# A change to a kernel

A Trainium2 kernel in raw Bass. Each change is traced through the code before it is run; then its result is given, and at the end why.

## The inputs

From the reference program:

~~~python
D_MODEL = 2048
BATCH = 1
SEQ = 128
DEPTH = 2
DEC_BATCH = 1
DEC_SEQ = 128
PAST_LEN = 128
GRID_W = 64
ROPE_THETA = 10000.0
Q_BLOCK = 128
EPS = 1e-6
HEAD_DIM = 128
N_EVEN = (DEPTH + 1) // 2
N_ODD = DEPTH // 2
DA_HEADS = 8
DA_SUB = HEAD_DIM // 2
GQ_HEADS = 8
GQ_KV_HEADS = 2
GQ_REP = GQ_HEADS // GQ_KV_HEADS
ML_HEADS = 8
ML_DK = 128
ML_DV = 128
ML_CHUNK = 64
ML_CONV = 3
MLA_HEADS = 8
MLA_Q_RANK = 512
MLA_KV_RANK = 256
MLA_NOPE = 128
MLA_ROPE = 64
MLA_V = 128
D_FF = 5632
FFN_CONV = 3
EVEN_WIDTHS = (DA_HEADS * HEAD_DIM, DA_HEADS * HEAD_DIM, DA_HEADS * HEAD_DIM,
               GQ_HEADS * HEAD_DIM, GQ_KV_HEADS * HEAD_DIM, GQ_KV_HEADS * HEAD_DIM)
ODD_WIDTHS = (ML_HEADS * ML_DK, ML_HEADS * ML_DK, ML_HEADS * ML_DV, ML_HEADS * ML_DV,
              4 * ML_HEADS, MLA_Q_RANK, MLA_KV_RANK, MLA_ROPE)
EVEN_IN = sum(EVEN_WIDTHS)
ODD_IN = sum(ODD_WIDTHS)
EVEN_MIX = DA_HEADS * HEAD_DIM + GQ_HEADS * HEAD_DIM
~~~

The reference program's inputs, by name, type and shape:

~~~text
x_prompt: float32 [1, 128, 2048]
x_sample: float32 [1, 128, 2048]
cache_da_k: float32 [1, 1, 8, 2, 128, 64]
cache_da_v: float32 [1, 1, 8, 128, 128]
cache_gq_k: float32 [1, 1, 2, 128, 128]
cache_gq_v: float32 [1, 1, 2, 128, 128]
cache_mla_ckv: float32 [1, 1, 128, 256]
cache_mla_kpe: float32 [1, 1, 128, 64]
state_ml_C: float32 [1, 1, 2, 8, 128, 128]
state_ml_n: float32 [1, 1, 2, 8, 128]
state_ml_m: float32 [1, 1, 2, 8]
c: float32 [1, 2048]
c_ctx: float32 [2048]
norm1_g: float32 [2, 2048]
norm2_g: float32 [2, 2048]
w_mod: float32 [2, 2048, 12288]
b_mod: float32 [2, 12288]
even_w_in: float32 [1, 2048, 4608]
even_w_out: float32 [1, 2048, 2048]
da_lambda: float32 [1, 4, 64]
da_subln_g: float32 [1, 128]
gq_q_norm_g: float32 [1, 128]
gq_k_norm_g: float32 [1, 128]
odd_w_in: float32 [1, 2048, 4960]
odd_w_out: float32 [1, 2048, 2048]
ml_conv_w: float32 [1, 3, 2048]
ml_conv_b: float32 [1, 2048]
ml_gate_b: float32 [1, 32]
ml_norm_g: float32 [1, 128]
mla_q_norm_g: float32 [1, 512]
mla_w_uq: float32 [1, 512, 1536]
mla_kv_norm_g: float32 [1, 256]
mla_w_ukv: float32 [1, 256, 2048]
ffn_w_up: float32 [2, 2048, 11264]
ffn_conv_w: float32 [2, 3, 11264]
ffn_conv_b: float32 [2, 11264]
ffn_w_down: float32 [2, 5632, 2048]
final_norm_g: float32 [2048]
~~~

## The kernel

This version passes the check below. Parts that the changes do not touch are left out, as marked.

~~~python
from contextlib import ExitStack
import concourse.bass as bass
import numpy as np
from concourse import mybir
F32 = mybir.dt.float32
F32R = mybir.dt.float32r
ALU = mybir.AluOpType
ACT = mybir.ActivationFunctionType
X_AXIS = mybir.AxisListType.X
P = 128
D = 2048
KD = D // P
T = 128
NT = 2 * T
DEPTH = 2
GRID_W = 64
EPS = 1e-6
HEADS = 8
KV_HEADS = 2
SUB = 64
Q_RANK, KV_RANK = 512, 256
NOPE = 128
D_FF = 5632
KF = D_FF // P
EVEN_TILES = 36
LAM_INIT = 0.8 - 0.6
MASKED = -1.0e30
RAW = 8
SPLIT = 4
CHUNKS = 2
SLABW = 512
GROUP = SLABW // P
# ... lines 33 to 39 stand in the diff
C_SEL = 1280
C_SUM = 1408
C_COLUMN = 1410
NCONST = 1441
QUAD = 32
# ... lines 45 to 83 left out
PCOL = {}
# ... lines 85 to 88 left out
NPAR = _at
# ... lines 90 to 127 left out
        self.sem, self.base = sem, 0
    def at(self, n):
        return self.base + n
    def advance(self, n):
        self.base += n
def wait(eng, sem, value):
    if not isinstance(value, int) or value > 0:
        eng.wait_ge(sem, value)
class Phase:
    def __init__(self, load, iters, groups, per_group, mods=0, iter0=0, by_halves=True):
        self.load, self.iters, self.groups, self.per_group, self.mods, self.iter0 = \
# ... lines 139 to 149 left out
        self.own_at = [s for s, slab in enumerate(self.seq) if slab[0] == "own"]
# ... lines 151 to 156 left out
        self.before = [("own", 0)] * RAW
# ... lines 158 to 166 left out
    def group(self, i, g):
        return self.group0 + i * self.groups + g
    def half(self, i, g):
        return self.half0 + i * self.groups + g
    def mod_group(self, i, j):
        return self.mod0 + i * self.mods + j
    def loads_of(self, slot):
        return (self.slabs - slot + RAW - 1) // RAW if self.slabs > slot else 0
    def first_bank(self, g):
        return 2 * ((self.group0 + g) % 2)
# ... lines 177 to 179 left out
    for n, ph in enumerate(phases):
        ph.own0, ph.group0, ph.mod0, ph.half0 = own, group, mod, half
        ph.slot0, ph.before = list(held), list(last)
# ... lines 183 to 192 left out
        ph.next = phases[n + 1] if n + 1 < len(phases) else None
# ... lines 194 to 203 left out
def over(ap, n):
    return ap.unsqueeze(len(ap.shape)).broadcast_to([*ap.shape, n])
def trunk(nc, ins, outs):
    ctx = ExitStack()
    with ctx:
        def sb(name, shape, dt=F32, scope=ctx):
            return scope.enter_context(nc.sbuf_tensor(name, shape, dt))
        def tally(name):
            return Tally(ctx.enter_context(nc.semaphore(name)))
        raw = sb("raw", [P, RAW, CHUNKS, SLABW])
# ... lines 214 to 216 left out
        const = sb("const", [P, NCONST])
        par = sb("par", [P, NPAR])
        mod = sb("mod", [P, DEPTH, 6 * KD, 2])
        norm_gain = sb("norm_gain", [P, DEPTH, 2, KD, 2])
# ... lines 221 to 226 stand in the diff
        ident = const[:, C_IDENT:C_IDENT + P]
        ones = const[:, C_ONES:C_ONES + P]
        landed = [tally(f"landed{s}") for s in range(RAW)]
        hi_done = tally("hi_done")
        lo_done = tally("lo_done")
        slab_used = tally("slab_used")
        mod_used = tally("mod_used")
        half_ready = tally("half_ready")
# ... lines 235 to 240 stand in the diff
        tap = [tally(f"tap{n}") for n in range(3)]
        silu_done = tally("silu_done")
        act_done = tally("act_done")
# ... lines 244 to 249 left out
        pool_step = tally("pool_step")
# ... lines 251 to 271 left out
        ph = {
            "mod": Phase(None, 4, 0, 0, mods=2),
            "even_in": Phase(plain(ins["even_w_in"], 0, 2), 4, 2, KS, mods=2),
            "even_in_end": Phase(plain(ins["even_w_in"], 8, 1), 1, 1, KS),
            ("out", 0): Phase(plain(ins["even_w_out"], 0, 2), 2, 2, KS, mods=2),
            ("up", 0): Phase(plain(ins["ffn_w_up0"], 0, 2), 2, 2, KS, mods=2),
# ... lines 278 to 323 left out
        def slab_landed(f, i, s):
            slot = s % RAW
            return landed[slot].sem, 16 * (f.slot0[slot] + i * f.loads_of(slot) + s // RAW + 1)
        def split_hi(act, f, i, o):
            q, s = f.own(i, o), f.own_at[o]
            act.wait_ge(*slab_landed(f, i, s))
            wait(act, slab_used.sem, q - SPLIT + 1)
            act.activation(w_hi[:, o % SPLIT], raw[:, s % RAW], ACT.Copy).then_inc(hi_done.sem, 1)
        def split_lo(dve, f, i, o):
            q, s = f.own(i, o), f.own_at[o]
            dve.wait_ge(hi_done.sem, q + 1)
# ... lines 335 to 347 stand in the diff
                    elif not last:
                        due = f, i + 1, ahead - owns
                    else:
                        due = f.next, 0, ahead - owns
                    if due[0] is not None:
                        split(eng, *due)
                        if also:
                            also(eng, *due)
            rolled(eng, f.iters, body)
            if not owns:
                for o in range(SPLIT):
                    split(eng, f.next, 0, o)
            return left_over(f, places)
# ... lines 361 to 364 left out
        def run_pieces(f, places, i, s, first, left=()):
# ... lines 366 to 377 left out
        def product_stream(pe, f, slab_products, left):
            places = placed(f, [], [None] * 3 + [lambda i, j: turn_mod(pe, f, i, j)])
            def body(i, first, last):
                for s, (kind, g, k) in enumerate(f.seq):
# ... lines 382 to 384 left out
                    else:
                        o = f.own_at.index(s)
                        pe.wait_ge(lo_done.sem, f.own(i, o) + 1)
                        if k == 0:
                            out = 2 * (f.group(i, g) - 1)
                            wait(pe, summed.sem, out - 1 if f.by_halves else out)
# ... lines 391 to 395 left out
                    run_pieces(f, places, i, s, first, left)
            rolled(pe, f.iters, body)
# ... lines 398 to 421 stand in the diff
            dve.wait_ge(rows_turned.sem, f.mod_group(i, j) + 1)
# ... lines 423 to 429 stand in the diff
        def tile_region(first_bank, t, rows=P):
            return banks[0:rows, first_bank + t // 2, NT * (t % 2):NT * (t % 2) + NT]
        def three_products(pe, made, hi, lo, x_hi, x_lo, start, stop, t):
# ... lines 433 to 436 left out
        def tile_products(pe, slot, first_bank, moving, start, stop, out):
            for t in range(GROUP):
                made = tile_region(first_bank, t)
# ... lines 440 to 453 left out
        with ExitStack() as scope:
# ... lines 455 to 457 left out
            first = ph[order[0]]
            with nc.Block() as block:
                @block.sync
                def _(sp):
                    sp.dma_start(par[:], ins["params"]).then_inc(small_in.sem, 16)
                    sp_first(sp, first)
                @block.gpsimd
# ... lines 465 to 470 stand in the diff
                    act.dma_start(lam_rows[:], ins["da_lambda"].rearrange("a b c -> a (b c)")
                                  .broadcast_to([P, 4 * SUB])).then_inc(lam_in.sem, 16)
# ... lines 473 to 482 left out
                def _(dve):
# ... lines 484 to 495 left out
                    dve.tensor_scalar(lam[:], lam[:], LAM_INIT, None, ALU.add).then_inc(dve_step.sem, 1)
# ... lines 497 to 499 left out
                    pe.wait_ge(act_step.sem, 1)
            small_in.advance(16)
# ... lines 502 to 563 stand in the diff
                    act.activation(xs[:, 4 * b:4 * b + 4, 0:NT], src[:, 4 * b:4 * b + 4], ACT.Copy).then_inc(A.sem, 1)
            def on_dve(dve):
                for b in range(4):
                    dve.wait_ge(A.sem, A.at(1 + b))
                    dve.tensor_tensor(xs[:, 4 * b:4 * b + 4, NT:2 * NT], src[:, 4 * b:4 * b + 4],
                                      xs[:, 4 * b:4 * b + 4, 0:NT].bitcast(F32), ALU.subtract).then_inc(V.sem, 1)
            return dict(act=on_act, dve=on_dve, steps=(4, 4, 0),
                        ready=lambda pe, k: pe.wait_ge(V.sem, V.at(1 + CHUNKS * k // 4)))
        def project(phases, operands, act_pieces, dve_pieces, moving=(None, None, None, None), products=None,
                    before=None):
# ... lines 574 to 590 left out
            with nc.Block() as block:
# ... lines 592 to 597 left out
                def _(act):
                    ahead("act", act)
                    left = []
                    for n, f in enumerate(phases):
# ... lines 602 to 608 stand in the diff
                def _(dve):
                    ahead("dve", dve)
                    left = []
                    for n, f in enumerate(phases):
# ... lines 613 to 619 stand in the diff
                def _(pe):
                    ahead("pe", pe)
                    left = []
                    for n, f in enumerate(phases):
                        own = products and products[n]
                        if own:
                            left = product_stream(pe, f, lambda i, s, g, k, f=f, own=own: own(pe, f, i, s, g, k), left)
                        else:
                            left = split_products(pe, f, operands[n], lambda i, o, f=f: ready(pe, f, i, o), left)
                    for _, call in left:
# ... lines 630 to 635 stand in the diff
            return banks[0:rows, f.first_bank(g) + n, :].rearrange("p (t n) -> p t n", t=2)
        def products_done(eng, f, i, g, n):
            if n == 0:
                eng.wait_ge(half_ready.sem, f.half(i, g) + 1)
            else:
                eng.wait_ge(slab_used.sem, group_used(f, i, g))
        def copy_out(dst, first=0):
            def piece(act, f, i, g):
                tile0 = first + GROUP * (i * f.groups + g)
                for n in range(2):
                    products_done(act, f, i, g, n)
# ... lines 647 to 668 stand in the diff
                for n in range(2):
                    products_done(act, f, i, g, n)
                    act.activation(u[:, 2 * n:2 * n + 2], half_made(f, g, n), ACT.Copy
                                   ).then_inc(summed.sem, 1)
            def middle(act, f, i, g):
                act.wait_ge(summed.sem, 2 * f.group(i, g) + 2)
                y_free(act, f, i, g)
                for t in range(GROUP):
                    mid = act.activation(y[:, g % 2, t], u[:, t], ACT.Identity, bias=bias(f, i, g, t),
                                         scale=weight(f, i, g, 1, t))
                mid.then_inc(tap[0].sem, 1)
            def neighbour(which):
                to, frm = ((1, 0), None, (0, 1))[which]
                before, after = (tap[0], tap[1]) if which == 0 else (tap[1], tap[2])
                def piece(dve, f, i, g):
                    dve.wait_ge(before.sem, before.at(count(f, i, g) + 1))
                    for t in range(GROUP):
                        yt = y[:, g % 2, t].rearrange("p (s n) -> p s n", s=2)[:, :, to:to + T - 1]
                        ut = u[:, t].rearrange("p (s n) -> p s n", s=2)[:, :, frm:frm + T - 1]
                        added = dve.scalar_tensor_tensor(yt, ut, weight(f, i, g, which, t), yt, ALU.mult, ALU.add)
# ... lines 689 to 702 stand in the diff
                bias_col = PCOL["ffn_conv_b"] + l * 2 * KF
                def column(base):
                    return lambda f, i, g, t: par[:, tiles_at(base + g * KF + t + GROUP * (i + f.iter0), 1)]
                def weight(f, i, g, which, t):
                    return column(conv_col + which * 2 * KF)(f, i, g, t)
                def y_free(act, f, i, g):
                    wait(act, act_done.sem, act_done.at(i + f.iter0))
                def silu(act, f, i, g):
                    if g == 0:
                        act.wait_ge(tap[2].sem, tap[2].at(f.group(i, g) - ups[0].group0 + 1))
                        act.activation(y[:, 0], y[:, 0], ACT.Silu).then_inc(silu_done.sem, 1)
                def multiply(dve, f, i, g):
                    if g == 1:
                        dve.wait_ge(tap[2].sem, tap[2].at(f.group(i, g) - ups[0].group0 + 1))
                        dve.wait_ge(silu_done.sem, silu_done.at(i + f.iter0 + 1))
                        dve.tensor_tensor(acts[:, tiles_at(GROUP * (i + f.iter0), GROUP), :], y[:, 0], y[:, 1], ALU.mult
                                          ).then_inc(act_done.sem, 1)
# ... lines 720 to 725 left out
                def moving_hi(act, f, i, s):
                    if s < f.per_group and isinstance(i, int) and i == 0:
                        act.wait_ge(act_done.sem, act_done.at(chunk0(s) // GROUP + 1))
                    act.activation(xs[:, slot_of(s), 0:NT], acts[:, chunk0(s):chunk0(s) + CHUNKS], ACT.Copy
                                   ).then_inc(mov_hi.sem, 1)
                def moving_lo(dve, f, i, s):
                    dve.wait_ge(mov_hi.sem, mov_hi.at(i * f.slabs + s + 1))
# ... lines 733 to 761 stand in the diff
            sq = flat[:, 0:n * NT].rearrange("p (n t) -> p n t", n=n)
            rows = P if together else n
# ... lines 764 to 969 left out
                            act.activation(w, w, ACT.Exp, scale=k["scale"]).then_inc(exped.sem, 1)
# ... lines 971 to 994 left out
        def even_layer(l):
            with ExitStack() as outer:
                mix = sb("mix0", [P, 2 * HEADS, NT], scope=outer)
                with ExitStack() as scope:
                    qkv = sb("qkv", [P, EVEN_TILES, NT], scope=scope)
                    kv_cache = sb("kv_cache", [P, 2, 10, P], scope=scope)
                    def load_cache(sp):
                        sp.dma_start(kv_cache[:, 0], ins["k_cache"]).then_inc(small_in.sem, 16)
# ... lines 1003 to 1015 stand in the diff
                        work = sb("work0", [P, 10, NT], scope=inner)
                        feature_rms(qkv[:, QB:KB + KV_HEADS], work,
                                    [(slice(0, HEADS), par[:, PCOL["gq_q_norm_g"]:PCOL["gq_q_norm_g"] + 1], 1.0),
# ... lines 1019 to 1072 left out
        VM, OM, QD, KV, PE_T = 0, 8, 16, 20, 22
        def mlstm(kq, prj, gates, mix):
            R = 2 * HEADS
            NEG_M, Z, A_, EM, WG = range(5)
            with ExitStack() as scope:
# ... lines 1078 to 1081 left out
                qa = sb("qa", [P, R, T], scope=scope)
# ... lines 1083 to 1088 left out
                with ExitStack() as inner:
                    gs, ex, lf, bs = (qa[0:R, a:b] for a, b in ((0, 4), (4, 6), (6, 8), (8, 10)))
# ... lines 1091 to 1097 stand in the diff
                    with nc.Block() as block:
                        @block.sync
                        def _(sp):
                            sp.dma_start(c0[:], ins["state"]).then_inc(small_in.sem, 16)
                            sp.wait_ge(V.sem, V.at(9))
                            sp.dma_start(outs["new_ml_m"], ms[0:HEADS, :, T - 1],
                                         allow_slow_non_contiguous=True).then_inc(stored.sem, 16)
# ... lines 1105 to 1111 stand in the diff
                            dve.tensor_scalar(gates[:], gates[:], gate_b[:], None, ALU.add).then_inc(V.sem, 1)
                            dve.tensor_scalar(kq[:, 0:HEADS], kq[:, 0:HEADS], P ** -0.5, None, ALU.mult)
                            dve.wait_ge(E.sem, E.at(1))
# ... lines 1115 to 1119 left out
                            dve.tensor_scalar(lf, f_rows, 0.0, None, ALU.min).then_inc(V.sem, 1)
                            dve.wait_ge(A.sem, A.at(2))
                            dve.wait_ge(V.sem, V.at(4))
                            dve.tensor_tensor(lf, lf, ex, ALU.subtract).then_inc(V.sem, 1)
# ... lines 1124 to 1130 stand in the diff
                            dve.wait_ge(V.sem, V.at(7))
                            for d in range(2):
                                sn = dve.tensor_tensor_scan(mm_[:, d], zz[:, d], zz[:, d], m0[:, d:d + 1],
                                                            ALU.max, ALU.max)
                            sn.then_inc(V.sem, 1)
                            dve.wait_ge(V.sem, V.at(8))
                            dve.tensor_tensor(ms[:], bs, mm_[:], ALU.add).then_inc(V.sem, 1)
# ... lines 1138 to 1341 left out
        def latent_attention(prj, mix):
            KEYS = 3 * T
            with ExitStack() as scope:
# ... lines 1345 to 1349 left out
                with ExitStack() as inner:
# ... lines 1351 to 1419 left out
                    def ukv_keys(act, f, i, g):
                        act.wait_ge(slab_used.sem, group_used(f, i, g))
                        act.activation(kn[:, 4 * g:4 * g + 4], banks[:, 0:4, 0:KEYS], ACT.Copy).then_inc(part_copied.sem, 2)
                    def ukv_values(dve, f, i, g):
                        dve.wait_ge(part_copied.sem, 2 * g + 2)
                        dve.tensor_copy(vt[:, :, 4 * g:4 * g + 4], banks[:, 4:7, :].rearrange("p t (h n) -> p t h n", h=4)
                                        ).then_inc(summed.sem, 2)
# ... lines 1427 to 1433 stand in the diff
                    def one(pe, h, out):
                        tok = slice(T * stream, T * stream + T)
# ... lines 1436 to 1445 left out
        def odd_layer(l):
            with ExitStack() as outer:
                mix = sb("mix1", [P, 2 * HEADS, NT], scope=outer)
                with ExitStack() as scope:
                    prj = sb("prj", [P, 23, NT], scope=scope)
                    gates = sb("gates", [4 * HEADS, NT], scope=scope)
                    with ExitStack() as rec:
# ... lines 1453 to 1460 stand in the diff
                            def column(base):
                                return lambda f, i, g, t: par[:, tiles_at(base + GROUP * (i * f.groups + g) + t, 1)]
# ... lines 1463 to 1466 left out
                            def y_free(act, f, i, g):
                                wait(act, silu_done.sem, silu_done.at(count(f, i, g) - 1))
# ... lines 1469 to 1483 left out
                            def tail_copy(act, f, i, g):
# ... lines 1485 to 1490 left out
                                else:
                                    act.activation(prj[:, QD + 3:QD + 5], half_made(f, g, 0), ACT.Copy)
                                    act.activation(prj[:, QD + 5], half_made(f, g, 1)[:, 0], ACT.Copy)
                                    act.activation(prj[0:SUB, PE_T], half_made(f, g, 1, SUB)[:, 1], ACT.Copy
                                                   ).then_inc(summed.sem, 2)
                            act_pieces, dve_pieces = convolution(u, y, weight, column(PCOL["ml_conv_b"]), count,
                                                                 y_free)
                            project([fq, ph["odd_vo"], ph["odd_tail"]],
                                    [lambda s, k: xs[:, CHUNKS * k:CHUNKS * k + CHUNKS]] * 3,
# ... lines 1500 to 1509 stand in the diff
            ffn(l)
# ... lines 1511 to 1556 stand in the diff
          "odd_w_out", "ml_conv_w", "ml_conv_b", "ml_gate_b", "ml_norm_g", "mla_q_norm_g", "mla_w_uq",
          "mla_kv_norm_g", "mla_w_ukv", "ffn_w_up", "ffn_conv_w", "ffn_conv_b", "ffn_w_down", "final_norm_g")
# ... lines 1559 to 1561 left out
def returned(r):
# ... lines 1563 to 1565 left out
    made = (y[0], y[1], da_k[None, None], r["new_da_v"].transpose(1, 0, 2)[None, None],
# ... lines 1567 to 1584 left out
~~~

## The check

Each version is built for the chip and then run in the instruction-level simulator with its race detector on. The run must end, and the outputs must be finite and agree with the reference within bounds. A version can fail by a data race, a semaphore race, a deadlock, NaN or inf, wrong values, a read of memory that it has not written, or a refusal by the build. The simulator fills memory that was never written with NaN and refuses most reads of bytes that still belong to an earlier tile.

## Change 1, to the kernel above

~~~diff
--- before.py
+++ after.py
@@ -33,7 +33,7 @@
 MOD_SLABS = KD // CHUNKS
 BATCH = 4
 MOD_GROUPS = 6 * D // SLABW
-MOD_ROWS, MOD_COLS = 4, 6
+MOD_BANK, SPREAD_BANK, SUM_BANK = 4, 6, 7
 C_IDENT, C_ONES, C_ROT_SUB, C_ROT_HD = 0, 128, 256, 384
 C_COS_SUB, C_SIN_SUB, C_COS_HD, C_SIN_HD = 512, 640, 768, 896
 C_MASK = 1024
@@ -221,6 +221,9 @@
         cond = sb("cond", [P, KD, QUAD])
         mod_rows = sb("mod_rows", [P, 2, SLABW])
         lam = sb("lam", [P, 1])
+        sums = sb("sums", [P, NT])
+        rt = sb("rt", [P, 2])
+        spare = sb("spare", [P, 1])
         gate_b = sb("gate_b", [4 * HEADS, 1])
         m0 = sb("m0", [2 * HEADS, 2])
         banks = ctx.enter_context(nc.psum_tensor("banks", [P, 8, 512], F32))
@@ -235,6 +238,18 @@
         part_copied = tally("part_copied")
         summed = tally("summed")
         resid = tally("resid")
+        squared = tally("squared")
+        paired = tally("paired")
+        folded = tally("folded")
+        norm_summed = tally("norm_summed")
+        norm_mean = tally("norm_mean")
+        norm_root = tally("norm_root")
+        norm_inv = tally("norm_inv")
+        norm_spread = tally("norm_spread")
+        normed = tally("normed")
+        modulated = tally("modulated")
+        xs_hi = tally("xs_hi")
+        xs_lo = tally("xs_lo")
         rows_out = tally("rows_out")
         rows_turned = tally("rows_turned")
         mod_done = tally("mod_done")
@@ -335,13 +350,15 @@
             wait(dve, slab_used.sem, q - SPLIT + 1)
             dve.tensor_tensor(w_lo[:, o % SPLIT], raw[:, s % RAW], w_hi[:, o % SPLIT].bitcast(F32),
                               ALU.subtract).then_inc(lo_done.sem, 1)
-        def split_stream(eng, f, split, places, also=None, left=()):
+        def split_stream(eng, f, split, places, also=None, left=(), beside=None):
             owns = len(f.own_at)
             def body(i, first, last):
                 for s, (kind, g, k) in enumerate(f.seq):
                     run_pieces(f, places, i, s, first, left)
                     if kind == "mod":
                         continue
+                    if beside and first:
+                        beside(eng, f.own_at.index(s))
                     ahead = f.own_at.index(s) + SPLIT
                     if ahead < owns:
                         due = f, i, ahead
@@ -398,24 +415,23 @@
             return left_over(f, places)
         def mod_products(pe, f, i, s, j, k):
             if k == 0:
-                wait(pe, rows_out.sem, f.mod_group(i, j) - 1)
+                wait(pe, mod_done.sem, f.mod_group(i, j) - 1)
             for c in range(CHUNKS):
                 n = CHUNKS * k + c
                 quad = QUAD * (n % QUADS)
-                mm = pe.matmul(banks[quad:quad + QUAD, MOD_ROWS + j % 2, :], cond[:, n, :], raw[:, s % RAW, c, :],
+                mm = pe.matmul(banks[quad:quad + QUAD, MOD_BANK + j % 2, :], cond[:, n, :], raw[:, s % RAW, c, :],
                                start=n < QUADS, stop=n >= KD - QUADS)
             return mm
         def copy_mod_rows(act, f, i, j):
             n = f.mod_group(i, j)
             act.wait_ge(mod_used.sem, f.mod_slab(i, MOD_SLABS * j + MOD_SLABS - 1) + 1)
             wait(act, rows_turned.sem, n - 1)
-            act.activation(mod_rows[:, j % 2, :], banks[:, MOD_ROWS + j % 2, :], ACT.Copy).then_inc(rows_out.sem, 1)
+            act.activation(mod_rows[:, j % 2, :], banks[:, MOD_BANK + j % 2, :], ACT.Copy).then_inc(rows_out.sem, 1)
         def turn_mod(pe, f, i, j):
             n = f.mod_group(i, j)
             pe.wait_ge(rows_out.sem, n + 1)
-            wait(pe, mod_done.sem, n - 1)
             for t in range(GROUP):
-                mm = pe.matmul(banks[:, MOD_COLS + j % 2, 2 * t:2 * t + 2], mod_rows[:, j % 2, P * t:P * t + P],
+                mm = pe.matmul(banks[:, MOD_BANK + j % 2, 2 * t:2 * t + 2], mod_rows[:, j % 2, P * t:P * t + P],
                                const[:, C_SUM:C_SUM + 2], start=True, stop=True)
             mm.then_inc(rows_turned.sem, 1)
         def add_mod_bias(dve, f, i, j):
@@ -423,7 +439,7 @@
             l, tile = mod_columns(f, i, j)
             bias = par[:, PCOL["b_mod"] + l * 6 * KD:PCOL["b_mod"] + (l + 1) * 6 * KD]
             dve.tensor_tensor(mod[:, l, tiles_at(tile, GROUP), :],
-                              banks[:, MOD_COLS + j % 2, 0:2 * GROUP].rearrange("p (t s) -> p t s", s=2),
+                              banks[:, MOD_BANK + j % 2, 0:2 * GROUP].rearrange("p (t s) -> p t s", s=2),
                               over(bias[:, tiles_at(tile, GROUP)], 2), ALU.add).then_inc(mod_done.sem, 1)
         def tiles_at(n, k):
             return slice(n, n + k) if isinstance(n, int) else bass.ds(n, k)
@@ -465,6 +481,7 @@
                 def _(pool):
                     pool.wait_ge(state_in.sem, 32)
                     pool.wait_ge(tokens_in.sem, 32)
+                    pool.memset(spare[:], 0.0).then_inc(resid.sem, 8)
                 @block.scalar
                 def _(act):
                     act.dma_start(const[:], ins["constants"]).then_inc(tokens_in.sem, 16)
@@ -502,62 +519,86 @@
             act_step.advance(2)
             dve_step.advance(5)
         A, V, E = act_step, dve_step, pe_step
-        def norm_before(l, n, xs, h, r, sums):
+        PARTS, LEAD = KD // CHUNKS, 3
+        def inverse_norm():
+            def on_pe(pe):
+                pe.wait_ge(folded.sem, folded.at(0))
+                for st in range(2):
+                    mm = pe.matmul(banks[:, SUM_BANK, 2 * st:2 * st + 2], sums[:, T * st:T * st + T],
+                                   const[:, C_ONES:C_ONES + 2], start=True, stop=True)
+                mm.then_inc(norm_summed.sem, 1)
+                pe.wait_ge(norm_inv.sem, norm_inv.at(1))
+                for st in range(2):
+                    mm = pe.matmul(banks[:, SPREAD_BANK, T * st:T * st + T], over(rt[:, st], P), ident,
+                                   start=True, stop=True)
+                mm.then_inc(norm_spread.sem, 1)
+            def on_act(act):
+                act.wait_ge(norm_mean.sem, norm_mean.at(1))
+                act.activation(rt[:], rt[:], ACT.Sqrt).then_inc(norm_root.sem, 1)
+            def on_dve(dve):
+                dve.wait_ge(norm_summed.sem, norm_summed.at(1))
+                dve.tensor_scalar(rt[:].unsqueeze(2), banks[:, SUM_BANK, 0:4].rearrange("p (s n) -> p s n", s=2)[:, :, 0:1],
+                                  1.0 / D, EPS, ALU.mult, ALU.add).then_inc(norm_mean.sem, 1)
+                dve.wait_ge(norm_root.sem, norm_root.at(1))
+                dve.reciprocal(rt[:], rt[:]).then_inc(norm_inv.sem, 1)
+                dve.wait_ge(norm_spread.sem, norm_spread.at(1))
+            return on_pe, on_act, on_dve
+        def norm_over():
+            for t in (norm_summed, norm_mean, norm_root, norm_inv, norm_spread):
+                t.advance(1)
+        def squares_over():
+            for t, n in ((resid, 8), (squared, 8), (paired, 7), (folded, 8)):
+                t.advance(n)
+        def norm_before(l, n, xs, h):
             gains, gain = norm_gain[:, l, n], par[:, PCOL[f"norm{n + 1}_g"] + l * KD:PCOL[f"norm{n + 1}_g"] + (l + 1) * KD]
             shifts, scales = mod[:, l, 3 * n * KD:(3 * n + 1) * KD, :], mod[:, l, (3 * n + 1) * KD:(3 * n + 2) * KD, :]
-            PARTS = ((0, 2), (2, 4), (4, 8), (8, 12), (12, 16))
-            MULTIPLIED, MODULATED, SPLIT_UP = (7, 9, 12, 15, 18), (8, 10, 13, 16, 19), (11, 14, 17, 20, 21)
-            def four(buf, b):
-                return buf[:, 4 * b:4 * b + 4]
-            def part(buf, b):
-                return buf[:, PARTS[b][0]:PARTS[b][1]]
-            def four_sum(b):
-                return sums[:, b]
+            sum_pe, sum_act, sum_dve = inverse_norm()
+            def tiles(b):
+                return slice(CHUNKS * b, CHUNKS * b + CHUNKS)
+            def modulate(act, b):
+                act.wait_ge(normed.sem, normed.at(b + 1))
+                for k in range(CHUNKS * b, CHUNKS * b + CHUNKS):
+                    for st in range(2):
+                        tile = h[:, k, T * st:T * st + T]
+                        made = act.activation(tile, tile, ACT.Identity, bias=shifts[:, k, st:st + 1],
+                                              scale=gains[:, k, st:st + 1])
+                made.then_inc(modulated.sem, 1)
+                act.wait_ge(modulated.sem, modulated.at(b + 1))
+                act.activation(xs[:, tiles(b), 0:NT], h[:, tiles(b)], ACT.Copy).then_inc(xs_hi.sem, 1)
+            def multiply(dve, b):
+                dve.tensor_tensor(h[:, tiles(b)], x[:, tiles(b)],
+                                  banks[:, SPREAD_BANK, 0:NT].unsqueeze(1).broadcast_to([P, CHUNKS, NT]), ALU.mult
+                                  ).then_inc(normed.sem, 1)
+            def low(dve, b):
+                dve.wait_ge(xs_hi.sem, xs_hi.at(b + 1))
+                dve.tensor_tensor(xs[:, tiles(b), NT:2 * NT], h[:, tiles(b)], xs[:, tiles(b), 0:NT].bitcast(F32),
+                                  ALU.subtract).then_inc(xs_lo.sem, 1)
             def on_act(act):
-                for b in range(4):
-                    act.activation(four(h, b), four(x, b), ACT.Square).then_inc(A.sem, 1)
-                act.wait_ge(V.sem, V.at(5))
-                act.activation(r[:], r[:], ACT.Sqrt).then_inc(A.sem, 1)
-                for b in range(len(PARTS)):
-                    act.wait_ge(V.sem, V.at(MODULATED[b]))
-                    act.activation(part(xs, b)[:, :, 0:NT], part(h, b), ACT.Copy).then_inc(A.sem, 1)
-            def on_pe(pe):
-                for b in range(4):
-                    pe.wait_ge(V.sem, V.at(1 + b))
-                    mm = pe.matmul(banks[:, 0, 0:NT], ones, four_sum(b), start=b == 0, stop=b == 3)
-                mm.then_inc(E.sem, 1)
+                sum_act(act)
+                for b in range(LEAD):
+                    modulate(act, b)
             def on_dve(dve):
-                for b in range(4):
-                    dve.wait_ge(A.sem, A.at(1 + b))
-                    dve.tensor_reduce(four_sum(b), four(h, b).rearrange("p k t -> p t k"), X_AXIS, ALU.add
-                                      ).then_inc(V.sem, 1)
                 dve.scalar_tensor_tensor(gains, scales, 1.0, over(gain, 2), ALU.add, ALU.mult)
-                dve.wait_ge(E.sem, E.at(1))
-                dve.tensor_scalar(r[:], banks[:, 0, 0:NT], 1.0 / D, EPS, ALU.mult, ALU.add).then_inc(V.sem, 1)
-                dve.wait_ge(A.sem, A.at(5))
-                dve.reciprocal(r[:], r[:]).then_inc(V.sem, 1)
-                dve.wait_ge(V.sem, V.at(6))
-                def low(b):
-                    dve.wait_ge(A.sem, A.at(6 + b))
-                    dve.tensor_tensor(part(xs, b)[:, :, NT:2 * NT], part(h, b), part(xs, b)[:, :, 0:NT].bitcast(F32),
-                                      ALU.subtract).then_inc(V.sem, 1)
-                for b, (k0, k1) in enumerate(PARTS):
-                    dve.tensor_tensor(part(h, b), part(x, b), r[:].unsqueeze(1).broadcast_to([P, k1 - k0, NT]), ALU.mult
-                                      ).then_inc(V.sem, 1)
-                    dve.wait_ge(V.sem, V.at(MULTIPLIED[b]))
-                    for k in range(k0, k1):
-                        for st in range(2):
-                            tile = h[:, k, T * st:T * st + T]
-                            ts = dve.tensor_scalar(tile, tile, gains[:, k, st:st + 1], shifts[:, k, st:st + 1],
-                                                   ALU.mult, ALU.add)
-                    ts.then_inc(V.sem, 1)
+                sum_dve(dve)
+                for b in range(LEAD):
+                    multiply(dve, b)
                     if b:
-                        low(b - 1)
-                low(len(PARTS) - 1)
+                        low(dve, b - 1)
+            def act_at(act, o):
+                if o + LEAD < PARTS:
+                    modulate(act, o + LEAD)
+            def dve_at(dve, o):
+                if o + LEAD < PARTS:
+                    multiply(dve, o + LEAD)
+                if o + LEAD <= PARTS:
+                    low(dve, o + LEAD - 1)
             def ready(pe, k):
-                b = max(n for n, (k0, _) in enumerate(PARTS) if k0 <= CHUNKS * k)
-                pe.wait_ge(V.sem, V.at(SPLIT_UP[b]))
-            return dict(act=on_act, pe=on_pe, dve=on_dve, steps=(10, 21, 1), ready=ready)
+                pe.wait_ge(xs_lo.sem, xs_lo.at(k + 1))
+            def over_():
+                norm_over()
+                for t in (normed, modulated, xs_hi, xs_lo):
+                    t.advance(PARTS)
+            return dict(act=on_act, pe=sum_pe, dve=on_dve, act_at=act_at, dve_at=dve_at, ready=ready, over=over_)
         def split_before(src, xs):
             def on_act(act):
                 for b in range(4):
@@ -602,7 +643,7 @@
                         left = split_stream(act, f, split_hi, placed(f, bound(act, f, act_pieces[n]),
                                                               bound(act, f, [copy_mod_rows])),
                                             also=also(moving[1]),
-                                            left=left)
+                                            left=left, beside=None if n else before.get("act_at"))
                     for _, call in left:
                         call()
                 @block.vector
@@ -613,7 +654,7 @@
                         left = split_stream(dve, f, split_lo, placed(f, bound(dve, f, dve_pieces[n]),
                                                               bound(dve, f, [None] * 5 + [add_mod_bias])),
                                             also=also(moving[2]),
-                                            left=left)
+                                            left=left, beside=None if n else before.get("dve_at"))
                     for _, call in left:
                         call()
                 @block.tensor
@@ -630,6 +671,8 @@
                         call()
             for counted, n in zip((A, V, E), before.get("steps", (0, 0, 0))):
                 counted.advance(n)
+            if "over" in before:
+                before["over"]()
         def group_used(f, i, g):
             return f.own(i, f.per_group * (g + 1) - 1) + 1
         def half_made(f, g, n, rows=P):
@@ -647,22 +690,46 @@
                     act.activation(dst[:, tiles_at(tile0 + 2 * n, 2), :], half_made(f, g, n), ACT.Copy
                                    ).then_inc(summed.sem, 1)
             return piece
-        def residual_pieces(tb, gate):
-            def multiply(dve, f, i, g):
-                wait(dve, resid.sem, f.group(i, g) - resid_skip[0])
-                tile0 = GROUP * (i * f.groups + g)
+        def square_half(act, sq, q, n):
+            act.wait_ge(resid.sem, resid.at(2 * q + n + 1))
+            if q:
+                act.wait_ge(folded.sem, folded.at(2 * q + n - 1))
+            act.activation(sq[:, 2 * n:2 * n + 2], x[:, GROUP * q + 2 * n:GROUP * q + 2 * n + 2], ACT.Square
+                           ).then_inc(squared.sem, 1)
+        def fold_half(dve, sq, q, n):
+            dve.wait_ge(squared.sem, squared.at(2 * q + n + 1))
+            a, b = sq[:, 2 * n], sq[:, 2 * n + 1]
+            if q == 0 and n == 0:
+                dve.tensor_tensor(sums[:], a, b, ALU.add).then_inc(folded.sem, 1)
+                return
+            dve.tensor_tensor(a, a, b, ALU.add).then_inc(paired.sem, 1)
+            dve.wait_ge(paired.sem, paired.at(2 * q + n))
+            dve.wait_ge(folded.sem, folded.at(2 * q + n))
+            dve.tensor_tensor(sums[:], sums[:], a, ALU.add).then_inc(folded.sem, 1)
+        def residual_pieces(tb, sq, gate):
+            def add_half(dve, f, i, g, n):
+                q = i * f.groups + g
+                products_done(dve, f, i, g, n)
+                if q:
+                    dve.wait_ge(resid.sem, resid.at(2 * q + n - 1))
+                tiles = slice(GROUP * q + 2 * n, GROUP * q + 2 * n + 2)
+                two = tb[:, 2 * n:2 * n + 2].rearrange("p t (s n) -> p t s n", s=2)
+                made = banks[:, f.first_bank(g) + n, :].rearrange("p (t s n) -> p t s n", t=2, s=2)
+                dve.tensor_tensor(two, made, over(gate[:, tiles, :], T), ALU.mult).then_inc(summed.sem, 1)
+                dve.wait_ge(summed.sem, 2 * f.group(i, g) + n + 1)
+                dve.tensor_tensor(x[:, tiles], x[:, tiles], tb[:, 2 * n:2 * n + 2], ALU.add).then_inc(resid.sem, 1)
+            def add(dve, f, i, g):
                 for n in range(2):
-                    products_done(dve, f, i, g, n)
-                    two = tb[:, 2 * n:2 * n + 2].rearrange("p t (s n) -> p t s n", s=2)
-                    made = banks[:, f.first_bank(g) + n, :].rearrange("p (t s n) -> p t s n", t=2, s=2)
-                    dve.tensor_tensor(two, made, over(gate[:, tiles_at(tile0 + 2 * n, 2), :], T), ALU.mult
-                                      ).then_inc(summed.sem, 1)
-            def update(dve, f, i, g):
-                dve.wait_ge(summed.sem, 2 * f.group(i, g) + 2)
-                xt = x[:, tiles_at(GROUP * (i * f.groups + g), GROUP), :]
-                dve.tensor_tensor(xt, xt, tb[:], ALU.add).then_inc(resid.sem, 1)
-            return [], [multiply, update]
-        resid_skip = [0]
+                    add_half(dve, f, i, g, n)
+            def fold(dve, f, i, g):
+                for n in range(2):
+                    fold_half(dve, sq, i * f.groups + g, n)
+            def square(act, f, i, g):
+                if i == 0 and g == 0:
+                    act.activation(spare[:], const[:, C_ONES:C_ONES + 1], ACT.Sqrt)
+                for n in range(2):
+                    square_half(act, sq, i * f.groups + g, n)
+            return [square], [add, fold]
         def convolution(u, y, weight, bias, count, y_free):
             def take(act, f, i, g):
                 wait(act, tap[2].sem, tap[2].at(count(f, i, g)))
@@ -689,14 +756,25 @@
                     added.then_inc(after.sem, 1)
                 return piece
             return [take, None, middle], [None, None, None, neighbour(0), None, neighbour(2)]
-        project([ph["mod"]], [None], [[]], [[]])
+        with ExitStack() as scope:
+            sq = sb("sq", [P, GROUP, NT], scope=scope)
+            def first_squares(act):
+                for q in range(KD // GROUP):
+                    for n in range(2):
+                        square_half(act, sq, q, n)
+            def first_folds(dve):
+                for q in range(KD // GROUP):
+                    for n in range(2):
+                        fold_half(dve, sq, q, n)
+            project([ph["mod"]], [None], [[]], [[]], before=dict(act=first_squares, dve=first_folds))
+            squares_over()
         def ffn(l):
             ups, down = [ph[k, l] for k in ("up", "up_end") if (k, l) in ph], ph["down", l]
             with ExitStack() as scope:
                 acts = sb(f"acts{l}", [P, KF, NT], scope=scope)
                 xs = sb(f"xs_ffn{l}", [P, KD, 2 * NT], F32R, scope)
-                r = sb(f"r_ffn{l}", [P, NT], scope=scope)
                 tb = sb(f"tb{l}", [P, GROUP, NT], scope=scope)
+                sq = sb(f"sq{l}", [P, GROUP, NT], scope=scope)
                 u = sb(f"u{l}", [P, GROUP, NT], scope=scope)
                 y = sb(f"y{l}", [P, 2, GROUP, NT], scope=scope)
                 conv_col = PCOL["ffn_conv_w"] + l * 3 * 2 * KF
@@ -733,29 +811,31 @@
                     dve.tensor_tensor(xs[:, slot_of(s), NT:2 * NT], acts[:, chunk0(s):chunk0(s) + CHUNKS],
                                       xs[:, slot_of(s), 0:NT].bitcast(F32), ALU.subtract).then_inc(mov_lo.sem, 1)
                 iters = sum(f.iters for f in ups)
-                resid_skip[0] += 2 * iters
-                act_resid, dve_resid = residual_pieces(tb, mod[:, l, 5 * KD:6 * KD, :])
+                act_resid, dve_resid = residual_pieces(tb, sq, mod[:, l, 5 * KD:6 * KD, :])
                 project([*ups, down], [lambda s, k: xs[:, CHUNKS * k:CHUNKS * k + CHUNKS]] * len(ups)
                         + [lambda s, k: xs[:, slot_of(s)]],
                         [[*act_pieces, None, None, None, silu]] * len(ups) + [act_resid],
                         [[*dve_pieces, multiply]] * len(ups) + [dve_resid],
                         moving=(down, moving_hi, moving_lo,
                                 lambda pe, f, i, s: pe.wait_ge(mov_lo.sem, mov_lo.at(i * f.slabs + s + 1))),
-                        before=norm_before(l, 1, xs, acts[:, 0:KD], r, tb))
+                        before=norm_before(l, 1, xs, acts[:, 0:KD]))
                 for t in tap:
                     t.advance(2 * iters)
                 for t in (silu_done, act_done):
                     t.advance(iters)
                 mov_hi.advance(down.iters * down.slabs)
                 mov_lo.advance(down.iters * down.slabs)
+                squares_over()
         def out_projection(l, mix):
             f = ph["out", l]
             with ExitStack() as scope:
                 xs = sb(f"xs_out{l}", [P, KD, 2 * NT], F32R, scope)
                 tb = sb(f"tb_out{l}", [P, GROUP, NT], scope=scope)
-                act_pieces, dve_pieces = residual_pieces(tb, mod[:, l, 2 * KD:3 * KD, :])
+                sq = sb(f"sq_out{l}", [P, GROUP, NT], scope=scope)
+                act_pieces, dve_pieces = residual_pieces(tb, sq, mod[:, l, 2 * KD:3 * KD, :])
                 project([f], [lambda s, k: xs[:, CHUNKS * k:CHUNKS * k + CHUNKS]], [act_pieces], [dve_pieces],
                         before=split_before(mix, xs))
+                squares_over()
         def feature_rms(src, work, gains, together=False, loads=None):
             n = src.shape[1]
             flat = work.rearrange("p n t -> p (n t)")
@@ -1003,13 +1083,10 @@
                         sp.dma_start(kv_cache[:, 1], ins["v_cache"]).then_inc(small_in.sem, 16)
                     with ExitStack() as inner:
                         xs = sb("xs_even", [P, KD, 2 * NT], F32R, inner)
-                        r = sb("r_even", [P, NT], scope=inner)
-                        tb = sb("tb_even", [P, GROUP, NT], scope=inner)
                         a, b = ph["even_in"], ph["even_in_end"]
                         project([a, b], [lambda s, k: xs[:, CHUNKS * k:CHUNKS * k + CHUNKS]] * 2,
                                 [[copy_out(qkv)], [copy_out(qkv, GROUP * a.iters * a.groups)]], [[], []],
-                                before=dict(norm_before(l, 0, xs, qkv[:, 0:KD], r, tb), sp=load_cache))
-                        resid_skip[0] += EVEN_TILES // GROUP
+                                before=dict(norm_before(l, 0, xs, qkv[:, 0:KD]), sp=load_cache))
                     QA, KA, VA, QB, KB, VB = 0, 8, 16, 24, 32, 34
                     turned = sb("turned0", [P, 20, P], scope=scope)
                     with ExitStack() as inner:
@@ -1091,7 +1168,7 @@
                     zz = sb("zz", [R, 2, T], scope=inner)
                     mm_ = sb("mm", [R, 2, T], scope=inner)
                     ms = sb("ms", [R, 2, T], scope=inner)
-                    zero = sb("zero", [R, T], scope=inner)
+                    zero = qa[0:R, 10]
                     n_end = sb("n_end", [R, 2], scope=inner)
                     f_rows = gs.rearrange("r (d k) t -> r d k t", k=2)[:, :, 1]
                     i_rows = gs.rearrange("r (d k) t -> r d k t", k=2)[:, :, 0]
@@ -1105,7 +1182,7 @@
                             sp.wait_ge(stored.sem, stored.at(16))
                         @block.gpsimd
                         def _(pool):
-                            pool.memset(zero[:], 0.0).then_inc(pool_step.sem, 1)
+                            pool.memset(zero, 0.0).then_inc(pool_step.sem, 1)
                             pool.memset(va[:, :, P:P + 1], 1.0)
                         @block.vector
                         def _(dve):
@@ -1124,7 +1201,7 @@
                             dve.wait_ge(V.sem, V.at(5))
                             dve.wait_ge(pool_step.sem, pool_step.at(1))
                             for d in range(2):
-                                sn = dve.tensor_tensor_scan(bs[:, d], lf[:, d], zero[:], 0.0, ALU.add, ALU.add)
+                                sn = dve.tensor_tensor_scan(bs[:, d], lf[:, d], zero, 0.0, ALU.add, ALU.add)
                             sn.then_inc(V.sem, 1)
                             dve.wait_ge(V.sem, V.at(6))
                             dve.tensor_tensor(zz[:], i_rows, bs, ALU.subtract).then_inc(V.sem, 1)
@@ -1427,7 +1504,6 @@
                     project([ph["uq"], ph["ukv"]], [None] * 2, [[uq_copy], [ukv_keys]], [[], [ukv_values]],
                             products=[uq_products, ukv_products],
                             before=dict(sp=lambda sp: sp.wait_ge(stored.sem, stored.at(0))))
-                    resid_skip[0] += 6
                     rotate(qp[:, :, T:NT], C_ROT_SUB, C_COS_SUB, C_SIN_SUB, work)
                 def score(stream):
                     cols = slice(0, T) if stream == 0 else slice(T, KEYS)
@@ -1453,8 +1529,6 @@
                         kq = sb("kq", [P, 2 * HEADS, NT], scope=rec)
                         with ExitStack() as inner:
                             xs = sb("xs_odd", [P, KD, 2 * NT], F32R, inner)
-                            r = sb("r_odd", [P, NT], scope=inner)
-                            tb = sb("tb_odd", [P, GROUP, NT], scope=inner)
                             u = sb("u_odd", [P, GROUP, NT], scope=inner)
                             y = sb("y_odd", [P, 2, GROUP, NT], scope=inner)
                             fq = ph["odd_qk"]
@@ -1500,10 +1574,9 @@
                                     [[*act_pieces, None, None, None, silu], [copy_out(prj)], [tail_copy]],
                                     [dve_pieces, [], []],
                                     products=[None, None, tail_products],
-                                    before=norm_before(l, 0, xs, prj[:, 0:KD], r, tb))
+                                    before=norm_before(l, 0, xs, prj[:, 0:KD]))
                             for t in (*tap, silu_done):
                                 t.advance(4)
-                            resid_skip[0] += 10
                         mlstm(kq, prj, gates, mix)
                     latent_attention(prj, mix)
                 out_projection(l, mix)
@@ -1511,46 +1584,30 @@
         even_layer(0)
         odd_layer(1)
         with ExitStack() as scope:
-            sq = sb("sq", [P, KD, NT], scope=scope)
-            sums = sb("sums_end", [P, 4, NT], scope=scope)
-            r = sb("r_end", [P, NT], scope=scope)
             y_out = sb("y_out", [P, KD, NT], scope=scope)
             g0 = PCOL["final_norm_g"]
+            sum_pe, sum_act, sum_dve = inverse_norm()
             with nc.Block() as block:
                 @block.sync
                 def _(sp):
                     for b in range(4):
-                        sp.wait_ge(V.sem, V.at(7 + b))
+                        sp.wait_ge(V.sem, V.at(1 + b))
                         sp.dma_start(outs["y"][:, 4 * b:4 * b + 4], y_out[:, 4 * b:4 * b + 4]).then_inc(stored.sem, 16)
                     sp.wait_ge(stored.sem, stored.at(64))
                 @block.scalar
                 def _(act):
-                    for b in range(4):
-                        act.activation(sq[:, 4 * b:4 * b + 4], x[:, 4 * b:4 * b + 4], ACT.Square).then_inc(A.sem, 1)
-                    act.wait_ge(V.sem, V.at(5))
-                    act.activation(r[:], r[:], ACT.Sqrt).then_inc(A.sem, 1)
+                    sum_act(act)
                 @block.vector
                 def _(dve):
-                    for b in range(4):
-                        dve.wait_ge(A.sem, A.at(1 + b))
-                        dve.tensor_reduce(sums[:, b], sq[:, 4 * b:4 * b + 4].rearrange("p k t -> p t k"), X_AXIS, ALU.add
-                                          ).then_inc(V.sem, 1)
-                    dve.wait_ge(E.sem, E.at(1))
-                    dve.tensor_scalar(r[:], banks[:, 0, 0:NT], 1.0 / D, EPS, ALU.mult, ALU.add).then_inc(V.sem, 1)
-                    dve.wait_ge(A.sem, A.at(5))
-                    dve.reciprocal(r[:], r[:]).then_inc(V.sem, 1)
-                    dve.wait_ge(V.sem, V.at(6))
-                    for b in range(4):
-                        for k in range(4 * b, 4 * b + 4):
-                            st = dve.scalar_tensor_tensor(y_out[:, k], x[:, k], par[:, g0 + k:g0 + k + 1], r[:],
-                                                          ALU.mult, ALU.mult)
-                        st.then_inc(V.sem, 1)
+                    sum_dve(dve)
+                    for k in range(KD):
+                        st = dve.scalar_tensor_tensor(y_out[:, k], x[:, k], par[:, g0 + k:g0 + k + 1],
+                                                      banks[:, SPREAD_BANK, 0:NT], ALU.mult, ALU.mult)
+                        if k % 4 == 3:
+                            st.then_inc(V.sem, 1)
                 @block.tensor
                 def _(pe):
-                    for b in range(4):
-                        pe.wait_ge(V.sem, V.at(1 + b))
-                        mm = pe.matmul(banks[:, 0, 0:NT], ones, sums[:, b], start=b == 0, stop=b == 3)
-                    mm.then_inc(E.sem, 1)
+                    sum_pe(pe)
 INPUTS = ("x_prompt", "x_sample", "cache_da_k", "cache_da_v", "cache_gq_k", "cache_gq_v", "cache_mla_ckv",
           "cache_mla_kpe", "state_ml_C", "state_ml_n", "state_ml_m", "c", "c_ctx", "norm1_g", "norm2_g", "w_mod",
           "b_mod", "even_w_in", "even_w_out", "da_lambda", "da_subln_g", "gq_q_norm_g", "gq_k_norm_g", "odd_w_in",
~~~

### Trace

1. Hunks in order.
 - Constants: mod rows and columns now share banks 4 and 5; SPREAD_BANK=6, SUM_BANK=7.
 - New persistent `sums` (1024 B), `rt` (8 B), `spare` (4 B), and 12 tallies.
 - `split_stream` gains `beside`, called on the first trip for each own slab.
 - Mod pipeline: the `mod_done` wait moves from `turn_mod` to `mod_products`.
 - Pool: memset of `spare` adds 8 to `resid`.
 - `inverse_norm` is new; `norm_before` is rewritten in 8 parts with LEAD 3.
 - `project` passes `beside` and calls `over`.
 - Residual: halves, squares and folds into `sums`; `resid_skip` is gone.
 - The mod project runs the first squares.
 - ffn, out, even and odd lose `r` (and, in even and odd, `tb`); ffn and out gain `sq`.
 - mlstm: `zero` becomes `qa[0:R, 10]`.
 - Final norm uses `sums` and bank 6.

2. Mod banks. Group n with parity j writes rows into bank 4+j. ACT copies them out and raises `rows_out` to n+1. `turn_mod` waits for n+1, then writes columns 0..7 of the same bank with `start=True`, which overwrites. DVE waits `rows_turned` n+1 and reads. Does group n+2 overwrite too early? Its k==0 waits `mod_done` >= (n+2)-1 = n+1, which is the add of group n. Group n+1 meanwhile uses the other bank, so PE, ACT and DVE never share one. The wait dropped from `turn_mod` is covered, since the rows of the same group already passed it.

3. Could that new wait hang PE? `turn_mod` of n is at place 3 and the DVE add at place 5, while group n+2 starts a whole 8-slab group after group n ends. PE has therefore issued the turn long before it waits, and DVE's add needs only that turn. No cycle.

4. First squares. `resid` is 8 from Pool in the earlier block, base 0, so `resid.at(1..8)` passes. Half h=2q+n writes `sq[2n:2n+2]`; for q>=1 it waits `folded.at(h-1)`, which is the fold of h-2, the previous user of the slot. Fold h=0 writes `sums` outright. For h=1: the pair add makes paired 1, the wait is `paired.at(1)`, and `folded.at(1)` protects `sums`. h=7: paired 7, folded 7, ending at 8. `squares_over` advances 8, 8, 7, 8, matching. `sums` is written before any read.

5. Residual. For h=0, no wait on `resid`; for h=2 `resid.at(1)` frees `tb[0:2]`; for h=7 `resid.at(6)` frees it from h=5. `summed` gets one increment per half, and the wait 2*group+n+1 matches. `resid` rises by 8 per project. ACT's square waits `resid.at(h+1)`, raised by DVE's add at place 0, which depends on PE only; the fold at place 1 waits ACT. Between them DVE's `split_lo` needs ACT's `split_hi`, which follows the square without needing that fold. No cycle.

6. Is `if q:` or `slice(GROUP*q...)` ever handed a loop register? "out" has 2 trips of 2 groups. For "down", `first_bank(g)` ignores i, so more than one trip needs an even group count; the 4 output groups then mean at most 2 trips. `last` is a Python branch that differs between those two trips, so both are traced separately with integers. Line 194 onward is not printed, but the shape of `body` supports this.

7. `inverse_norm` values. The matmul with `sums[:, T*st:+T]` stationary and two ones columns gives out[t, n] = sum over partitions, [128, 2] in bank 7. The second `start=True` clears bits, not data, as the Trainium skill's PSUM page states. DVE takes column 0 of each pair into `rt` [P,2,1], times 1/D plus EPS; ACT takes the root, DVE the reciprocal. The spread: lhsT[k,m]=rt[k], identity moving, so out[m,n]=rt[n] on every partition, 256 columns of bank 6. Waits: folded base, norm_summed 1, norm_mean 1, norm_root 1, norm_inv 1, norm_spread 1: a straight chain across PE, DVE and ACT. `over(rt[:, st], P)` is a step-0 stationary operand along the free dimension; partitions still come from dim 0.

8. `norm_before` pipeline. on_dve: multiply 0, 1, low 0, multiply 2, low 1. on_act: modulate 0, 1, 2. At o=0: DVE multiply 3 and low 2 (needs xs_hi 3, made in on_act); ACT modulate 3 (needs normed 4, DVE at o=0). At o=1: low 3 needs xs_hi 4 from ACT's o=0. Between, ACT's `split_hi` of slab 4 waits `slab_used` for slab 0, where PE needs xs_lo 1, already made. At o=4: multiply 7, low 6; at o=5: low 7, while `o + LEAD <= PARTS` gives 8<=8. At o=6 nothing. Counts reach 8 each, and `over_` advances 8. PE at slab k waits xs_lo k+1, made two slab positions earlier on DVE.

9. Do interleaved mod pieces break this? At own slab o DVE has already finished low(o+1) and split_lo(o+3), so PE can pass every earlier slab. ACT's `copy_mod_rows` and DVE's `add_mod_bias` therefore wait only on reachable work.

10. `gains` written on DVE, read by ACT as scale: it precedes the multiply whose `normed` increment ACT awaits, on the VectorE queue, which is strict FIFO. `shifts` were made in earlier projects; concurrent `add_mod_bias` writes other tiles.

11. Scratch `h` is alive longer now: `qkv[:, 0:KD]` against `copy_out`, which writes tiles 0..3 after group 0. Its wait on `half_ready` or `slab_used` follows PE's slab 7, which awaited xs_lo 8, hence low 7, the last read of `h`. In ffn `multiply` writes `acts` only after group 1. For odd, `copy_out(prj)` comes in a later phase. Ordered.

12. Bank 6 is read by DVE up to own slab 4; own groups use banks 0..3 and mods 4, 5. Each multiply has one PSUM tensor operand, x being in SBUF, so the one-PSUM-input rule holds. The final `scalar_tensor_tensor` likewise, and its V counts 1..4 match `V.at(1 + b)`.

13. `zero` in `qa` slot 10: gs, ex, lf, bs fill 0..9. Pool's memset is awaited through `pool_step.at(1)`. Other users of `qa` inside that block lie in unprinted lines.

14. ffn: acts 45056, xs 32768, tb, sq and u 4096 each, y 8192 = 98304 B, over roughly 101 KB persistent: under about 208 KiB with several KiB left. The mlstm total cannot be formed; there 1036 B were added and 512 B removed.

15. No fault found. The riskiest access is ACT's and DVE's work on `h` running beside the products, closed by `pe.wait_ge(xs_lo.sem, xs_lo.at(k + 1))` before the group's `half_ready`. Remaining doubts are mlstm space and the builder's view of the step-0 stationary operand. The version is expected to pass.

Verdict before the run: it passes the check (chance of passing: 83 in 100).

### Result

The version passed the check. It also gave the right result on a Trainium2 chip.

## Why change 1 passed

A near version failed with a data race:

~~~text
RaceCondition: Single-core race (core 0)
WRITE(x) without proper synchronization with prior op READ(x) which is Activation instruction #678, but this WRITE is only synchronized with Activation instructions through #676.
Prior Instruction I-7258 : ACT Activation wait:S[resid]>=9 out=[dt.float32@sq0_set:[[1024, 128], [1, 512]]] in=[dt.float32@x_set:[[4096, 128], [1, 512]], 0, 1, 0] func=ActivationFunctionType.Square  update:S[squared]++1
Current Instruction I-8285 : DVE TensorTensor wait:S[summed]>=71 out=[dt.float32@x_set:[[4096, 128], [1, 512]]] in=[dt.float32@x_set:[[4096, 128], [1, 512]], dt.float32@tb0_set:[[1024, 128], [1, 512]]] op=AluOpType.add  update:S[resid]++1
~~~

From that version to this one:

~~~diff
--- before.py
+++ after.py
@@ -523,5 +523,5 @@
         def inverse_norm():
             def on_pe(pe):
-                pe.wait_ge(folded.sem, folded.at(8))
+                pe.wait_ge(folded.sem, folded.at(0))
                 for st in range(2):
                     mm = pe.matmul(banks[:, SUM_BANK, 2 * st:2 * st + 2], sums[:, T * st:T * st + T],
@@ -547,4 +547,5 @@
             for t in (norm_summed, norm_mean, norm_root, norm_inv, norm_spread):
                 t.advance(1)
+        def squares_over():
             for t, n in ((resid, 8), (squared, 8), (paired, 7), (folded, 8)):
                 t.advance(n)
@@ -767,4 +768,5 @@
                         fold_half(dve, sq, q, n)
             project([ph["mod"]], [None], [[]], [[]], before=dict(act=first_squares, dve=first_folds))
+            squares_over()
         def ffn(l):
             ups, down = [ph[k, l] for k in ("up", "up_end") if (k, l) in ph], ph["down", l]
@@ -824,4 +826,5 @@
                 mov_hi.advance(down.iters * down.slabs)
                 mov_lo.advance(down.iters * down.slabs)
+                squares_over()
         def out_projection(l, mix):
             f = ph["out", l]
@@ -833,4 +836,5 @@
                 project([f], [lambda s, k: xs[:, CHUNKS * k:CHUNKS * k + CHUNKS]], [act_pieces], [dve_pieces],
                         before=split_before(mix, xs))
+                squares_over()
         def feature_rms(src, work, gains, together=False, loads=None):
             n = src.shape[1]
~~~

The easiest place to break was the ffn project. Its `before` reads the squares that the out projection left, and its own "down" phase raises the same `resid`, `squared`, `paired` and `folded` again. Both are traced inside one `project` call, and `before["over"]()` runs only at the end of that call, after both have been traced.

The passing code closes this with `squares_over()` right after the out projection's `project`. When ffn is traced the base of `resid` is therefore 16: 8 from the Pool memset and 8 from the out projection. The first square of "down" waits `resid.at(1)` = 17, which only the first "down" add can raise. `folded.at(0)` is then 16, the out projection's full count.

In the near version the advance stood inside `norm_over`. The base was still 8, so that square waited `S[resid]>=9`, as the message prints, a value the out projection had already reached. The Square into `sq0` could read `x` before the add from `tb0` wrote it, so the read was unordered. The add's `summed>=71` is 2*35+0+1, a group's first half.

The deciding rule comes from the code: `at(n)` is base plus n, and the base must be advanced before the next user is traced, where that user starts its n over. The message confirms it.

The trace in hindsight. The forecast was right. Steps 4 and 5 decided it: the half counts 8, 8, 7, 8 and `resid.at(h+1)` recount correctly. Step 5 never worked out the base inside ffn, where 17 and 9 differ, and the closing risk in step 15 was a different access.

Step 1 is false: "ffn, out, even and odd lose `r`". The out projection had no `r`; ffn, even, odd and the final norm lose one.

Steps 6 and 9 to 11 lean partly on unprinted lines (`rolled`, `placed`, `mod_columns`, group order), and step 14's "roughly 101 KB" includes the unprinted size of `par`. The pass settles the doubts about mlstm space and the step-0 stationary operand for this build.

To carry over. When one traced region both consumes a counter's last round and starts its next, compute each wait's absolute value there and check that the base was advanced before the region was traced.
